# A change to a kernel

A Trainium2 kernel in raw Bass. Each change is traced through the code before it is run; then its result is given, and at the end why.

## The inputs

From the reference program:

~~~python
D_MODEL = 1024
BATCH = 1
SEQ = 256
DEPTH = 2
CHUNK = 64
HG_HEADS = 4
HG_DK = 128
HG_W = HG_HEADS * HG_DK
RET_HEADS = 4
RET_DK = 128
RET_DV = 256
RET_QK = RET_HEADS * RET_DK
RET_V = RET_HEADS * RET_DV
ML_HEADS = 4
ML_DK = 128
ML_DV = 256
ML_QK = ML_HEADS * ML_DK
ML_V = ML_HEADS * ML_DV
CONV_W = 4
D_FF = 4 * D_MODEL
EPS = 1e-6
GATE_CAP = 15.0
ROPE_BASE = 10000.0
N_EVEN = (DEPTH + 1) // 2
N_ODD = DEPTH // 2
EVEN_IN = 4 * HG_W + 2 * RET_QK + 2 * RET_V
EVEN_OUT = HG_W + RET_V
ODD_IN = 2 * ML_QK + 2 * ML_V + 2 * ML_HEADS
DEPTH_2 = 1
N_HEADS = 8
HEAD_DIM = 128
ATTN_WIDTH = N_HEADS * HEAD_DIM
CONV_WIDTH = 1024
CONV_K = 3
MOBA_BLOCK = 256
MOBA_TOPK = 3
Q_CHUNK = 8
N_BUCKETS = 32
MAX_DISTANCE = 128
IN_WIDTHS = (ATTN_WIDTH, ATTN_WIDTH, ATTN_WIDTH, ATTN_WIDTH,
             CONV_WIDTH, CONV_WIDTH, CONV_WIDTH, CONV_WIDTH,
             D_MODEL, D_MODEL)
IN_COLS = sum(IN_WIDTHS)
IN_OFFSETS = tuple(int(o) for o in np.cumsum(IN_WIDTHS)[:-1])
def setup_inputs(seed=0):
    out = dict(first_inputs(seed))
    for name, value in second_inputs(seed + 1).items():
        if name != "x":
            out[name + "_2"] = value
    return out
def setup_inputs(seed=0):
    import zlib
    import numpy as np
    out = dict(_drawn_inputs(seed))
    spreads = {}
    factors = {'hg_lower_bound': 2.934,
     'od_conv_b': 7.458,
     'norm_g_2': 8.0,
     'rel_bias_2': 64.0,
     'w_o_attn_2': 3.774}
    for name, (base, spread) in spreads.items():
        noise = np.random.default_rng([zlib.crc32(name.encode()), seed]).standard_normal(out[name].shape)
        drawn = base * np.exp(spread * noise) if base else spread * noise
        out[name] = __import__('jax').numpy.asarray(drawn.astype(out[name].dtype))
    for name, factor in factors.items():
        out[name] = (out[name] * factor).astype(out[name].dtype)
    return out
~~~

## The kernel

This version passes the check below. Parts that the changes do not touch are left out, as marked.

~~~python
from contextlib import ExitStack
import numpy as np
import concourse.bass as bass
from concourse import mybir
F32 = mybir.dt.float32
F32R = mybir.dt.float32r
U8 = mybir.dt.uint8
ALU = mybir.AluOpType
ACT = mybir.ActivationFunctionType
AX_X = mybir.AxisListType.X
P = 128
D = 1024
SEQ = 256
KT = D // P
TT = SEQ // P
CHUNK = 64
HEADS = 4
DK = 128
# ... lines 19 to 25 left out
UCOLS = 256
UELEMS = KT * UCOLS
RING = 4
AHEAD = 3
# ... lines 30 to 38 left out
LEVELS = (64, 32, 16, 8, 4, 2, 1)
R_NORM = 0
# ... lines 41 to 44 left out
ROWS1 = 121
R2_C, R2_NORM, R2_BADA, R2_CONVW = 0, 8, 16, 40
ROWS2 = 64
def shape_tables():
    f32 = np.float32
    tbl = np.zeros((P, T_END), f32)
    half = P // 2
# ... lines 52 to 72 left out
    masks = np.zeros((P, len(LEVELS) + 1, P), f32)
# ... lines 74 to 81 left out
QK_ORDER = (0, 2, 1, 3)
ML_SCORES = (2, 3, 7, 2)
def weight_units():
    us = []
    def cols(w, c0, n, role):
        us.extend(("F", w, 0, c0 + UCOLS * i, role, i) for i in range(n // UCOLS))
    def wide(w, c0, n, role, first=0):
# ... lines 89 to 113 left out
        for role, c0 in (("cc", 5120), ("cx", 6144), ("cb", 4096), ("cg", 7168)):
# ... lines 115 to 132 left out
UNITS = weight_units()
NU = len(UNITS)
SLABS = {"F": KT, "C": KT, "T": 4, "B": 2}
# ... lines 136 to 154 left out
    elif _role in UPS:
# ... lines 156 to 180 left out
def at(role, i=0):
    return next(u for u, it in enumerate(UNITS) if it[4] == role and it[5] == i)
# ... lines 183 to 196 left out
SPLIT_OF, LOW_OF, _low = {}, {}, {"dve": 0, "ada": 0}
# ... lines 198 to 205 left out
def build(nc, a, out):
    ctx = ExitStack()
    with ctx:
# ... lines 209 to 215 left out
        raw = place("raw", (P, RING, UELEMS), F32)
        wh = place("wh", (P, RING, UELEMS), F32R)
# ... lines 218 to 231 left out
        h_back = place("h_back", (P, 2, KT, P), F32R, arena_at + 4 * 7168)
        tables = place("tables", (P, 1792), F32)
        masks_at = cursor[0]
        masks = place("masks", (P, 9, P), U8)
        bias = place("bias", (P, ATT_HEADS, SEQ), F32, masks_at - 7168)
        wh_end = place("wh_end", (P, UELEMS), F32R, masks_at - 7168)
        ident = place("ident", (P, P), F32)
        col1 = place("col1", (P, ROWS1), F32)
        col2 = place("col2", (P, ROWS2), F32)
        wg = place("wg", (P, KT, 8), F32)
        mod = place("mod", (P, 24), F32)
# ... lines 243 to 247 left out
        rs = place("rs", (P, 32), F32)
# ... lines 249 to 262 left out
        sm = place("sm", (P, 2, 2), F32)
        assert cursor[0] <= nc.sbuf_usable_end, (cursor[0], nc.sbuf_usable_end)
        PS = [ctx.enter_context(nc.psum_tensor(f"bank{i}", [P, 512], F32)) for i in range(8)]
# ... lines 266 to 274 stand in the diff
            "conv gmm gz gcap gsp gbm g gT M Mb fls fl warg w msc ms mout mvar msd mc y_ml qk "
            "wide c_prod c_gated cg_act ag_act u asc lg mxn gle aexp p tr pt aout aout_v mcm merged acc_free4 acc_free5 d_gain "
            "fin_x fin_ssq fin_b fin_sd fin_rs fin_g fin_act fin_dve"
        ).split()
        S = {n: ctx.enter_context(nc.semaphore("s_" + n)) for n in names}
        raw_sem = [S["raw0"], S["raw1"], S["raw2"], S["raw3"]]
# ... lines 281 to 283 left out
        def view(lo, *dims):
            v = ar[:, lo:lo + int(np.prod(dims))]
            if len(dims) == 1:
                return v
            if len(dims) == 2:
                return v.rearrange("p (a b) -> p a b", a=dims[0])
            return v.rearrange("p (a b c) -> p a b c", a=dims[0], b=dims[1])
# ... lines 291 to 293 left out
        g_qk = view(0, HEADS, 2, SEQ)
# ... lines 295 to 326 left out
        work_t = wf.rearrange("p (t d) -> p t d", t=TT)
        hh, hl = hx[:, :, 0, :], hx[:, :, 1, :]
# ... lines 329 to 349 left out
        def x_bank(k):
            return PS[4 + k // 2][:, (k % 2) * SEQ:(k % 2 + 1) * SEQ]
# ... lines 352 to 356 left out
            return 4 * (n - 1) + 2 * t + half + 1
        def tokens(t):
            return slice(t * P, (t + 1) * P)
# ... lines 360 to 365 stand in the diff
            return at("cc") - 1 + (3 * h) // 2
        def acc(t, half):
            return PS[4 + 2 * t + half]
# ... lines 369 to 410 left out
        def wait_evac(eng, u, t=None):
            eng.wait_ge(S["evac_act"] if EVAC[UNITS[u][4]] == "act" else S["evac_dve"], EVAC_AT[u, t])
# ... lines 413 to 415 left out
        def wait_used(eng, u):
            eng.wait_ge(S["used"], u + 1 - sum(kind == "C" for kind, *_ in UNITS[:u + 1]))
# ... lines 418 to 421 left out
        def unit_src(u):
            kind, w, r0, c0, _, _ = UNITS[u]
            n, cols = P * SLABS[kind], UELEMS // SLABS[kind]
            return a[w][r0:r0 + n, c0:c0 + cols].rearrange("(k p) c -> p k c", p=P)
        def part(t, u):
            if u in OWN and t is not raw:
                if u == OWN[0]:
                    return hx_flat[:, 0:UELEMS] if t is wh else hx_flat[:, UELEMS:2 * UELEMS]
                return (wh_end if t is wh else wl_end)[:, :]
            return t[:, u % RING, :]
        def slot(t, u):
            return part(t, u).rearrange("p (k c) -> p k c", k=SLABS[UNITS[u][0]])
        def wait_home(eng, u):
            if u in OWN:
                wait_used(eng, last_of("ma"))
                eng.wait_ge(S["lg"], ATT_HEADS)
                eng.wait_ge(S["p"], ATT_HEADS)
# ... lines 439 to 444 stand in the diff
            return PS[PAIR_OF[u][g]]
        def wide_home(u, g):
# ... lines 447 to 462 left out
        def _(eng):
            eng.dma_start(x[:, 0, :], a["x"][0:P, :]).then_inc(S["d_x0"], 16)
            eng.dma_start(x[:, 1, :], a["x"][P:2 * P, :]).then_inc(S["d_x1"], 16)
            for u in range(NU):
# ... lines 467 to 478 left out
                if u == at("mv"):
                    eng.wait_ge(S["y_ret"], 2)
                    eng.dma_start(tables[:, 0:384], a["tbl"][:, T_CAUSAL:T_CAUSAL + 384]).then_inc(S["d_causal"], 16)
                for n, (v, i) in enumerate((("up0", 3), ("up0", 8), ("up1", 3), ("up1", 8))):
                    if u == at(v, i):
                        if n % 2 == 0:
                            eng.wait_ge(S["yl_turn"], turn_count(n, len(TURNS[n]) - 1))
                        else:
                            eng.wait_ge(S["x_n"], 4 * n)
# ... lines 488 to 490 left out
                if u == at("aq", 1):
                    eng.wait_ge(S["mod"], 12)
                    eng.dma_start(gate_dram.rearrange("o (k p) -> p (o k)", p=P), mod[:, 16:24],
                                  allow_slow_non_contiguous=True).then_inc(S["d_gate"], 16)
                if u == at("out5"):
                    eng.wait_ge(S["aout"], ATT_HEADS)
                    eng.wait_ge(S["d_gate"], 16)
                    eng.dma_start(fin_gate, gate_dram.broadcast_to([P, D])).then_inc(S["d_gain"], 16)
                    eng.dma_start(fin_gain, a["final_gain"].broadcast_to([P, D])).then_inc(S["d_gain"], 16)
                if u == at("av"):
# ... lines 501 to 503 left out
                    src = scratch_dram
                    eng.dma_start(bias[:, :, :], bass.AP(tensor=src.tensor, offset=src.offset,
# ... lines 506 to 515 stand in the diff
                for half, done in enumerate((S["fin_act"], S["fin_dve"])):
                    if (t, half) != (1, 0):
                        eng.wait_ge(done, t + 1)
# ... lines 519 to 521 left out
        def _(eng):
            def mm(o, l, r, start, stop):
                return eng.matmul(o, l, r, start=start, stop=stop, skip_group_check=True)
            def a_first(u):
                def both(w, h, k, first=False, last=False):
# ... lines 527 to 547 stand in the diff
            def t_first(u, n):
                if n not in LATE:
                    x_turn(n, 0)
                for t in range(TT):
                    dst = PS[t][:, :]
                    wait_bank(eng, u, t)
                    for k in range(KT):
                        v = u + k // 4
                        if t == 0 and k % 4 == 0:
                            eng.wait_ge(S["hi"], SPLIT_OF[v] + 1)
                            wait_low(eng, v)
                        eng.wait_ge(S["hh"], h_count(n, t, k))
                        mm(dst, hh[:, k, tokens(t)], slot(wh, v)[:, k % 4, :], k == 0, False)
                        mm(dst, hh[:, k, tokens(t)], slot(wl, v)[:, k % 4, :], False, False)
                    for k in range(KT):
# ... lines 563 to 565 left out
                        eng.wait_ge(S["hl"], h_count(n, t, k))
                        m = mm(dst, hl[:, k, tokens(t)], slot(wh, v)[:, k % 4, :], False, k == KT - 1)
                        if (t, k) == (1, 3):
                            m.then_inc(S["used"], 1)
                    m.then_inc(S["t0"] if t == 0 else S["used"], 1)
# ... lines 571 to 588 left out
            def f_up(u):
                layer, i = UPS.index(UNITS[u][4]), UNITS[u][5]
                for turn_of, one in enumerate((high_part, low_part) if i % 2 == 0 else (low_part, high_part)):
                    for g in range(2):
# ... lines 593 to 600 left out
                        if turn_of == 1:
                            m.then_inc(S["used" if g else "up_half"], 1)
            def f_wide(u):
# ... lines 604 to 610 left out
                for turn_of, one in enumerate((high_part, low_part) if n % 2 == 0 else (low_part, high_part)):
                    if turn_of == 1 and u in LOW_LAST:
                        wait_low(eng, u)
                    for g in range(2):
                        m = one(wide_bank(u, g), u, g, turn_of == 0)
                m.then_inc(S["used"], 1)
# ... lines 617 to 627 stand in the diff
                        m = mm(o[:, g * SEQ:(g + 1) * SEQ], w_lo[:, k, g * P:(g + 1) * P], hh[:, k, :], False, k == KT - 1)
                m.then_inc(S["used"], 1)
            def f_forward(u):
                w_hi, w_lo, o = slot(wh, u), slot(wl, u), bank(u)
                wait_bank(eng, u, BANK_OF[u])
                for g in range(2):
                    for k in range(KT):
                        c, dst = slice(g * P, (g + 1) * P), o[:, g * SEQ:(g + 1) * SEQ]
# ... lines 636 to 638 left out
                        if (g, k) == (1, KT - 1):
                            m.then_inc(S["used"], 1)
                        if u == at("mqk"):
                            gate_product(KT * g + k)
            def t_forward(u):
                k0 = 4 * (UNITS[u][5] % 2)
                w_hi, w_lo = slot(wh, u), slot(wl, u)
                for t in range(TT):
                    if k0 == 0:
                        wait_bank(eng, u, t)
                    c, dst = slice(t * P, (t + 1) * P), PS[t][:, :]
                    h_hi, h_lo = hh[:, :, c], hl[:, :, c]
                    if t == 1 and UNITS[u][4] == "hi":
                        eng.wait_ge(S["h_back"], 2)
# ... lines 653 to 663 left out
            def b_part(u, t, half, first, last):
                role, i = UNITS[u][4:]
                w_hi, w_lo = slot(wh, u), slot(wl, u)
# ... lines 667 to 701 left out
            def b_last():
                first = at("out6")
                for t in range(TT):
                    eng.wait_ge(S["yl6"], 2 * t + 2)
                    for half in range(2):
                        if (t, half) == (1, 1):
                            continue
                        for u in range(first, NU):
                            if (t, half) == (0, 0):
                                eng.wait_ge(S["hi"], SPLIT_OF[u] + 1)
# ... lines 712 to 716 left out
                for piece in range(2):
                    for u in range(first, NU):
                        m = b_piece(u, piece, u == first, u == NU - 1)
                        if piece == 1:
                            m.then_inc(S["used"], 1)
                    if piece == 0:
                        m.then_inc(S["piece"], 1)
            def b_piece(u, piece, first, last):
                i, dst = UNITS[u][5], end_piece(piece)
                for k in range(2):
                    w_hi, w_lo = slot(wh, u)[:, k, end_columns(piece)], slot(wl, u)[:, k, end_columns(piece)]
                    y_hi, y_lo = yh[:, 2 * i + k, P:2 * P], yl[:, 2 * i + k, P:2 * P]
                    mm(dst, y_hi, w_hi, first and k == 0, False)
                    mm(dst, y_hi, w_lo, False, False)
                    m = mm(dst, y_lo, w_hi, False, last and k == 1)
                return m
            def x_turn(n, t):
                for k in range(KT):
                    if k % 4 == 0:
# ... lines 736 to 761 stand in the diff
                eng.wait_ge(S["d_small"], 16 * 3)
                eng.transpose(PS[3][:, SEQ:SEQ + ROWS2], rows2[0:ROWS2, :], ident[0:ROWS2, 0:ROWS2])
                mm(PS[3][0:ATT_HEADS, 0:SEQ], rel_in, onehot, True, True).then_inc(S["colsT"], 1)
            def level_scores(i):
                half, lv = items[i]
                dst = PS[2 + i % 2]
# ... lines 768 to 780 left out
            def gated_out():
                eng.wait_ge(S["pred"], len(items))
                for t in range(TT):
                    for h in range(HEADS):
                        dst, d = PS[2 + t][:, h * DK:(h + 1) * DK], slice(h * DK, (h + 1) * DK)
# ... lines 786 to 890 left out
            for u in range(NU):
                kind, _, _, _, role, i = UNITS[u]
                if u == at("out6"):
# ... lines 894 to 900 stand in the diff
                if u in SECOND:
                    pass
                elif role in WIDE:
                    f_wide(u)
                elif u in LOW_LAST:
                    f_low_last(u)
                elif u in GROUP_AT:
# ... lines 908 to 981 left out
        def _(eng):
            steps = [0]
            def link(ins):
                steps[0] += 1
                ins.then_inc(S["step_dve"], 1)
                eng.wait_ge(S["step_dve"], steps[0])
            def tt(o, x, y, op):
                return eng.tensor_tensor(o, x, y, op)
            def ts(o, x, c1, c2, op0, op1=ALU.bypass):
                return eng.tensor_scalar(o, x, c1, c2, op0, op1)
            def stt(o, x, c, y, op0, op1):
                return eng.scalar_tensor_tensor(out=o, in0=x, scalar=c, in1=y, op0=op0, op1=op1)
            def split(u):
                eng.wait_ge(raw_sem[u % RING], 16 * (u // RING + 1))
                eng.wait_ge(S["hi"], SPLIT_OF[u] + 1)
                wait_home(eng, u)
                tt(part(wl, u), part(raw, u), part(wh, u).bitcast(F32),
                   ALU.subtract).then_inc(S["lo_dve"], 1)
            def mod_rows(u):
                eng.wait_ge(raw_sem[u % RING], 16 * (u // RING + 1))
# ... lines 1002 to 1004 left out
                if i >= 2:
                    eng.wait_ge(S["ada_sum"], i - 1)
                w, o = slot(raw, u), mod_part(i)
                link(ts(o, w[:, 0, :], cf[:, 0:1], None, ALU.mult))
                for k in range(1, KT - 1):
                    link(stt(o, w[:, k, :], cf[:, k:k + 1], o, ALU.mult, ALU.add))
                stt(o, w[:, KT - 1, :], cf[:, KT - 1:KT], o, ALU.mult, ALU.add).then_inc(S["lo_ada"], 1)
            def gain(n, g):
                if n < 4:
                    c = R_NORM + 32 * (n // 2) + 16 * (n % 2) + g
                    return col1[:, c:c + 1]
                return gs[:, g:g + 1]
# ... lines 1017 to 1042 stand in the diff
            def x_new(p, t, last_gain):
                eng.wait_ge(S["ysd"], 2 * p + t + 1)
                link(last_gain)
                link(eng.reciprocal(rs[:, 2 + t:3 + t], sd[:, 2 + t:3 + t]))
                for half in range(2):
                    stt(x[:, t, half_of(half)], yg[:, t, half_of(half)], rs[:, 2 + t:3 + t], x[:, t, half_of(half)],
                        ALU.mult, ALU.add).then_inc(S["x_n"], 1)
            def x_scaled(n, t):
                link(x_root(n, t))
                for half in range(2):
                    ts(work_t[:, t, half_of(half)], x[:, t, half_of(half)], rs[:, t:t + 1], None, ALU.mult).then_inc(S["x_w"], 1)
            def h_low(n, t, part):
                eng.wait_ge(S["hh"], h_count(n, t, 4 * part + 3))
                if n in LATE:
                    for k in range(4 * part, 4 * part + 4):
                        stt(hl[:, k, tokens(t)], x_half(t, k), gain(n, k), hh[:, k, tokens(t)].bitcast(F32), ALU.mult,
                            ALU.subtract).then_inc(S["hl"], 1)
                else:
# ... lines 1061 to 1064 left out
                    tt(hl[:, c, tokens(t)], h_shift[:, c, tokens(t)], hh[:, c, tokens(t)].bitcast(F32),
                       ALU.subtract).then_inc(S["hl"], 4)
            def hand_over(n, u):
# ... lines 1068 to 1094 left out
                if n == 2:
                    eng.wait_ge(S["hl"], h_count(n, 1, KT - 1))
                    tt(work[:, :, :], hh[:, :, :].bitcast(F32), hl[:, :, :].bitcast(F32), ALU.add).then_inc(S["wk"], 1)
            eng.memset(ones[:, :], 1.0).then_inc(S["const"], 1)
            eng.memset(eps[:, :], EPS).then_inc(S["const"], 1)
# ... lines 1100 to 1102 left out
            def lower_columns():
                link(tt(lbs[:, 2, :], low[0], low[1], ALU.max))
                link(tt(lbs[:, 2, :], lbs[:, 2, :], low[2], ALU.max))
                for r in range(3):
                    tt(lb[:, r, :], low[r], lbs[:, 2, :], ALU.subtract).then_inc(S["low"], 1)
            def small_columns():
                eng.wait_ge(S["colsT"], 2)
                tensor(col2[:, :], PS[3][:, SEQ:SEQ + ROWS2]).then_inc(S["cols"], 1)
                tensor(u_row[:, P - 1:P - 1 + SEQ], PS[3][0:ATT_HEADS, 0:SEQ]).then_inc(S["u"], 1)
            prenorm_first()
            def rope(u):
                i, which = UNITS[u][5], 0 if UNITS[u][4] == "rq" else 1
                dst = r_qk[:, 2 * i:2 * i + 2, which, :]
                j, swapped = rope_at(u)
                ps = bank(u)[:, :].rearrange("p (h t) -> p h t", h=2)
                def both(x):
# ... lines 1119 to 1124 stand in the diff
                tt(dst, dst, swapped, ALU.add).then_inc(S["rope"], 1)
            def conv_taps(u):
                i = UNITS[u][5]
                pair = QK_ORDER[i]
                ps = m_raw[:, i, :, :]
                wait_evac(eng, u)
                link(tt(ps, ps, x_rms(2), ALU.mult))
# ... lines 1132 to 1288 left out
            def before(u):
# ... lines 1290 to 1347 left out
                if u == at("mog"):
                    ml_probs(2)
                    ml_probs(3)
                    for g in range(2):
                        pair, part = m_s[:, 2 * g:2 * g + 2, :], den_part(g).rearrange("p (h t) -> p h t", h=2)
                        eng.wait_ge(S["ms"], 2 * g + 2)
                        tensor(part[:, :, 0:P], pair[:, :, 0:P]).then_inc(S["den_fold"], 1)
# ... lines 1355 to 1395 left out
            for u in range(-AHEAD, NU):
# ... lines 1397 to 1409 left out
                if u == at("hq"):
# ... lines 1411 to 1413 left out
                    for h in range(HEADS):
                        c = slice(h * SEQ, (h + 1) * SEQ)
                        m = eng.tensor_tensor_scan(g_b[:, c], reset, g_lf[:, c], 0.0, ALU.mult, ALU.add)
                    m.then_inc(S["b"], 1)
                    eng.wait_ge(S["b"], 1)
                if u == at("hq", 1):
                    small_columns()
                for s in splits_at(u)[u in GROUP_AT:]:
                    if s == 0:
                        continue
                    if split_by(s) == "dve":
                        split(s)
                    if split_by(s) == "ada":
                        mod_rows(s)
                if u == at("out6"):
# ... lines 1429 to 1434 stand in the diff
                    tensor(masks[:, 0:8, :].rearrange("p l t -> p (l t)"), mask_rows).then_inc(S["masks"], 1)
                if u == -1:
                    eng.wait_ge(S["lowe"], 1)
                    link(tt(lbs[:, 2, :], lb[:, 0, :], lb[:, 1, :], ALU.add))
                    link(tt(lbs[:, 2, :], lbs[:, 2, :], lb[:, 2, :], ALU.add))
                    link(eng.reciprocal(lbs[:, 3, :], lbs[:, 2, :]))
                    link(tt(lbs[:, 0, :], lb[:, 0, :], lbs[:, 3, :], ALU.mult))
                    link(ts(lbs[:, 1, :], lbs[:, 0, :], -1.0, 1.0, ALU.mult, ALU.add))
# ... lines 1443 to 1446 left out
                for j, v in enumerate((at("mqk", 1), at("mqk", 2), at("mqk", 3), at("mv", 2))):
                    if u == v:
                        conv_taps(at("mqk", j))
                if UNITS[u - 1][4] == "cg":
                    c = UNITS[u - 1][5]
                    eng.wait_ge(S["c_gated"], c + 1)
# ... lines 1453 to 1458 stand in the diff
                    rope(u)
                elif role == "ada":
                    eng.wait_ge(S["ada_sum"], i + 1)
                    c = slice(2 * i, 2 * i + 2)
                    total = mod_total(i).rearrange("p (g f) -> p g f", g=2)
                    link(tt(total, total, ident[:, :].unsqueeze(1).broadcast_to([P, 2, P]), ALU.mult))
                    link(eng.tensor_reduce(mod[:, c], total, AX_X, ALU.add))
                    tt(mod[:, c], mod[:, c], col2[:, R2_BADA + 2 * i:R2_BADA + 2 * i + 2], ALU.add).then_inc(S["mod"], 1)
                    if i == 7:
                        eng.wait_ge(S["mod"], 8)
                        link(stt(gs[:, :], mod[:, KT:2 * KT], 1.0, col2[:, R2_NORM:R2_NORM + KT], ALU.add, ALU.mult))
                elif role in ("up0", "up1"):
                    def halves(t):
                        return t.rearrange("p (g t) -> p g t", g=2)
                    for g in range(2):
# ... lines 1474 to 1476 left out
                        tt(up_home(i)[:, c], o[:, 0:SEQ], up_home(i)[:, c], ALU.add).then_inc(S["up_sum"], 1)
                    eng.wait_ge(S["up_sum"], n + 1)
                    stt(halves(up_home(i)), halves(up_home(i)), 0.0, x_rms(1 if role == "up0" else 3),
                        ALU.max, ALU.mult).then_inc(S["evac_dve"], 1)
# ... lines 1481 to 1559 left out
        def _(eng):
            def act(o, x, f, **more):
                return eng.activation(o, x, f, **more)
            def high(u):
                eng.wait_ge(raw_sem[u % RING], 16 * (u // RING + 1))
                wait_home(eng, u)
                eng.copy(part(wh, u), part(raw, u)).then_inc(S["hi"], 1)
            def root(o, stat, n):
                return act(o, stat, ACT.Sqrt, scale=1.0 / n, bias=eps[:, 0:1])
            def squares(o, x, col, done):
                act(o, x, ACT.Square, accum_out=st[:, col:col + 1]).then_inc(done, 1)
            def x_root(n, t):
                squares(junk_x[:, t, :], x[:, t, :], 4 + t, S["x_ssq"])
                eng.wait_ge(S["x_ssq"], 2 * n + t + 1)
                root(sd[:, t:t + 1], st[:, 4 + t:5 + t], D).then_inc(S["x_sd"], 1)
            def x_root_halves(n):
                eng.wait_ge(S["x_n"], x_count(n, 0, 0))
                squares(junk_x[:, 0, half_of(0)], x[:, 0, half_of(0)], 24, S["x_hsq"])
                eng.wait_ge(S["x_hsq"], 1)
                act(st[:, 26:27], st[:, 24:25], ACT.Identity, scale=1.0 / D, bias=eps[:, 0:1]).then_inc(S["x_hb"], 1)
                eng.wait_ge(S["x_n"], x_count(n, 0, 1))
                squares(junk_x[:, 0, half_of(1)], x[:, 0, half_of(1)], 25, S["x_ssq"])
# ... lines 1582 to 1604 stand in the diff
                if half == 0:
                    eng.wait_ge(S["ysq"], 4 * p + 2 * t + 1)
                    act(st[:, 8 + t:9 + t], st[:, 2 * t:2 * t + 1], ACT.Identity, scale=1.0 / D,
# ... lines 1608 to 1613 left out
            def h_high(n, t):
                for k in range(KT):
                    if k % 4 == 0:
                        eng.wait_ge(S["x_t"], 4 * n + 2 * t + k // 4 + 1)
# ... lines 1618 to 1622 left out
                    m.then_inc(S["hh"], 1)
# ... lines 1624 to 1656 left out
            def turn_high(p, j):
                bank_j, blocks = turned(p, j)
                eng.wait_ge(S["turn"], turn_count(p, j))
                act(blocks_of(yh, blocks), bank_j.rearrange("p (k t) -> p k t", k=2), ACT.Copy,
                    scale=turn_gain(p, j)).then_inc(S["yh"], 1)
# ... lines 1662 to 1687 left out
            def hidden_high(u):
# ... lines 1689 to 1694 left out
                eng.copy(flat2(yh, i % RING), up_home(i)).then_inc(S["yh"], 1)
            def gate_silu(i):
                wait_evac(eng, at("ag", i))
                pair = a_g[:, 2 * i:2 * i + 2, :]
                act(pair, pair, ACT.Silu).then_inc(S["ag_act"], 1)
            def t_evac(u, t):
# ... lines 1701 to 1711 left out
                if SECOND.get(u) in LATE:
                    eng.wait_ge(S["x_rs"], 2 * (SECOND[u] - 1) + t + 1)
                x_in = PS[t][:, :]
                if role in ("uw0", "uw1"):
                    m = act(wf[:, half_of(t)], x_in, ACT.Relu, scale=rs[:, t:t + 1])
                else:
                    dst = {"hi": g_v, "hgate": g_gate, "rv": r_v, "rgate": r_gate, "mv": m_v, "mog": m_og, "av": a_v,
# ... lines 1719 to 1725 stand in the diff
                        m = act(o, x_in, ACT.Sigmoid, scale=rs[:, t:t + 1])
                    elif role in ("mc", "ma"):
                        m = act(o, x_in, ACT.Sigmoid)
                    else:
                        m = eng.copy(o, x_in)
                m.then_inc(S["evac_act"], 1)
            def before(u):
# ... lines 1733 to 1788 left out
                for h in range(ATT_HEADS):
                    if u == a_unit(h) + 4:
# ... lines 1791 to 1793 left out
                        eng.copy(wf[:, 768 + 384 * (h % 2):768 + 384 * (h % 2 + 1)], PS[4][:, 0:384]).then_inc(S["pt"], 1)
# ... lines 1795 to 1801 left out
            for u in range(-AHEAD, NU):
# ... lines 1803 to 1805 left out
                    t_evac(u + 1, 0)
                if u in SECOND:
                    t_evac(u, 1)
                if u == at("out6"):
                    merged_high(0)
                for s in splits_at(u)[u in GROUP_AT:]:
                    if s in SPLIT_OF and s >= 2 and u not in (0, at("hq"), at("hq", 1)):
                        high(s)
                if u == at("out6"):
                    merged_high(1)
                if u == -1:
                    eng.wait_ge(S["low"], 3)
                    act(lb[:, :, :], lb[:, :, :], ACT.Exp).then_inc(S["lowe"], 1)
# ... lines 1819 to 1821 left out
                if u == at("hi", 1):
# ... lines 1823 to 1830 left out
                if UNITS[u - 1][4] == "cg":
                    wait_evac(eng, u - 1)
                    act(c_t, c_t, ACT.Silu).then_inc(S["cg_act"], 1)
                if UNITS[u - 1][4] == "ag":
                    gate_silu(UNITS[u - 1][5])
                ps = bank(u)[:, :] if UNITS[u][0] == "F" and role not in UPS + WIDE else None
# ... lines 1837 to 1848 stand in the diff
                        act(cf[:, :], col2[:, R2_C:R2_C + KT], ACT.Silu).then_inc(S["c_act"], 1)
                elif role in ("uw0", "uw1") and u in SECOND:
                    for t in range(TT):
                        wait_evac(eng, u, t)
                        act(wf[:, half_of(t)], wf[:, half_of(t)], ACT.Square).then_inc(S["sq"], 1)
                elif UNITS[u][0] == "T" and i % 2 == 1 and u not in SECOND:
                    for t in range(u == at("hi", 1), TT):
                        t_evac(u, t)
                elif role in ("rq", "rk"):
# ... lines 1858 to 1862 left out
                    for lo, hi in ((0, half), (half, 0)):
                        eng.copy(swapped[lo:lo + half], pair[hi:hi + half]).then_inc(S["swap"], 1)
# ... lines 1865 to 1892 left out
            for t in range(TT):
# ... lines 1894 to 1916 left out
                act(fin_t[:, t, half_of(0)], fin_p[:, t, half_of(0)], ACT.Copy,
                    scale=rs[:, 8 + t:9 + t]).then_inc(S["fin_act"], 1)
# ... lines 1919 to 1934 left out
                eng.tensor_copy(h_back[:, part, :, :], h[:, :, 2 * P - 1:P - 1:-1].bitcast(F32)).then_inc(S["h_back"], 1)
# ... lines 1936 to 1980 left out
~~~

## The check

Each version is built for the chip and then run in the instruction-level simulator with its race detector on. The run must end, and the outputs must be finite and agree with the reference within bounds. A version can fail by a data race, a semaphore race, a deadlock, NaN or inf, wrong values, a read of memory that it has not written, or a refusal by the build. The simulator fills memory that was never written with NaN and refuses most reads of bytes that still belong to an earlier tile.

## Change 1, to the kernel above

~~~diff
--- before.py
+++ after.py
@@ -266,9 +266,9 @@
         scratch_dram = nc.dram_tensor("bias_scratch", (ATT_HEADS, 384), F32, kind="Internal").ap()
         gate_dram = nc.dram_tensor("gate_scratch", (1, D), F32, kind="Internal").ap()
         names = (
-            "raw0 raw1 raw2 raw3 raw_half hi hi_half lo_half lo_dve used evac_act evac_dve "
+            "raw0 raw1 raw2 raw3 raw_q0 raw_q1 raw_q2 raw_h0 hi hi_piece hi_half lo_piece lo_dve used evac_act evac_dve "
             "up_half up_low up_sum x_row x_hsq x_hb d_x0 d_x1 d_rows d_small d_tables d_causal d_wg d_u d_bias d_out d_grow d_gate piece fin_c "
-            "const d_masks masks cols colsT step_dve lo_ada mod x_ssq x_sd x_rs den_fold den_sum x_own x_w x_n x_t ada_sum h_back hh hl hpart wk hturn "
+            "const d_masks masks cols colsT step_dve lo_ada mod x_ssq x_sd x_rs den_fold den_sum x_own x_w x_n x_t ada_sum h_back hh hl hpart h_scaled x_rs0 x_bc0 wk hturn "
             "ysq yb ysd yh yl_pool yl_dve yl6 acc mturn "
             "low lowe c_act f lf k_hg b diff e z smm pred hout t0 "
             "swap rope rmm rdec rout msq esq esd ers y_ret y_hg turn yl_turn y_src sq "
@@ -360,6 +360,7 @@
         LATE = (1, 2, 3)
         x_row = {1: view(10240, SEQ), 2: tables[:, 384:384 + SEQ], 3: view(10240, SEQ)}
         row_part = view(10496, SEQ)
+        x_row0, back_pick = view(4096, SEQ), view(4352, P)
         def x_rms(n):
             return x_row[n].unsqueeze(1).broadcast_to([P, 2, SEQ])
         def a_unit(h):
@@ -439,6 +440,11 @@
                 eng.wait_ge(S["pt"], ATT_HEADS)
             elif u >= RING:
                 wait_used(eng, u - RING)
+        def pieces_landed(u):
+            return (S["raw_q0"], S["raw_q1"], S["raw_q2"], raw_sem[0]) if u == 0 else (S["raw_h0"], raw_sem[1])
+        def piece_of(u, n):
+            w = KT // len(pieces_landed(u))
+            return slice(w * n, w * n + w)
         def bank(u):
             return PS[BANK_OF[u]]
         def wide_bank(u, g):
@@ -506,10 +512,10 @@
                                                          ap=[[1, P], [384, ATT_HEADS], [1, SEQ]])).then_inc(S["d_bias"], 16)
                 if u >= RING:
                     wait_low(eng, u - RING)
-                if u == 0:
-                    for half, landed in enumerate((S["raw_half"], raw_sem[0])):
-                        c = slice(4 * half, 4 * half + 4)
-                        eng.dma_start(slot(raw, 0)[:, c, :], unit_src(0)[:, c, :]).then_inc(landed, 16)
+                if u < 2:
+                    for n, landed in enumerate(pieces_landed(u)):
+                        c = piece_of(u, n)
+                        eng.dma_start(slot(raw, u)[:, c, :], unit_src(u)[:, c, :]).then_inc(landed, 16)
                 else:
                     eng.dma_start(slot(raw, u), unit_src(u)).then_inc(raw_sem[u % RING], 16)
             for t in range(TT):
@@ -527,21 +533,21 @@
                     for g in range(2):
                         m = mm(bank(u)[:, g * SEQ:(g + 1) * SEQ], w[:, k, g * P:(g + 1) * P], h[:, k, :], first and g == 0, last)
                     return m
-                for half in range(2):
-                    if half == 0:
-                        eng.wait_ge(S["hi_half"], 1)
+                for n in range(4):
+                    if n < 3:
+                        eng.wait_ge(S["hi_piece"], n + 1)
                     else:
                         eng.wait_ge(S["hi"], SPLIT_OF[u] + 1)
-                    for k in range(4 * half, 4 * half + 4):
+                    for k in range(2 * n, 2 * n + 2):
                         eng.wait_ge(S["hh"], k + 1)
                         both(slot(wh, u), hh, k, first=k == 0)
-                    if half == 0:
-                        eng.wait_ge(S["lo_half"], 1)
+                    if n < 3:
+                        eng.wait_ge(S["lo_piece"], n + 1)
                     else:
                         wait_low(eng, u)
-                    for k in range(4 * half, 4 * half + 4):
+                    for k in range(2 * n, 2 * n + 2):
                         both(slot(wl, u), hh, k)
-                    for k in range(4 * half, 4 * half + 4):
+                    for k in range(2 * n, 2 * n + 2):
                         eng.wait_ge(S["hl"], k + 1)
                         m = both(slot(wh, u), hl, k, last=k == KT - 1)
                 m.then_inc(S["used"], 1)
@@ -617,11 +623,17 @@
             def f_low_last(u):
                 w_hi, w_lo, o = slot(wh, u), slot(wl, u), bank(u)
                 wait_bank(eng, u, BANK_OF[u])
-                for g in range(2):
-                    for k in range(KT):
-                        c, dst = slice(g * P, (g + 1) * P), o[:, g * SEQ:(g + 1) * SEQ]
-                        mm(dst, w_hi[:, k, c], hh[:, k, :], (g, k) == (0, 0), False)
-                        mm(dst, w_hi[:, k, c], hl[:, k, :], False, False)
+                for n in range(2):
+                    if n == 0:
+                        eng.wait_ge(S["hi_half"], 1)
+                    else:
+                        eng.wait_ge(S["hi"], SPLIT_OF[u] + 1)
+                    for g in range(2):
+                        for k in range(4 * n, 4 * n + 4):
+                            c, dst = slice(g * P, (g + 1) * P), o[:, g * SEQ:(g + 1) * SEQ]
+                            mm(dst, w_hi[:, k, c], hh[:, k, :], (g, k) == (0, 0), False)
+                            mm(dst, w_hi[:, k, c], hl[:, k, :], False, False)
+                root_spread()
                 wait_low(eng, u)
                 for g in range(2):
                     for k in range(KT):
@@ -736,26 +748,30 @@
                         if n in LATE:
                             eng.wait_ge(S["x_n"], x_count(n, t, k // 4))
                         else:
-                            eng.wait_ge(S["x_w"], TT + 2 * t + k // 4 + 1)
+                            eng.wait_ge(S["x_w"], 2 * t + k // 4 + 1)
                     src = x if n in LATE else work_t
                     m = eng.transpose(x_half(t, k), src[:, t, k * P:(k + 1) * P], ident[:, :])
                     if k % 4 == 3:
                         m.then_inc(S["x_t"], 1)
             def x_turn_first():
                 for t in range(TT):
-                    eng.wait_ge(S["x_w"], t + 1)
+                    eng.wait_ge((S["d_x0"], S["d_x1"])[t], 16)
                     for k in range(KT):
-                        m = eng.transpose(x_bank(k)[:, t * P:(t + 1) * P], work_t[:, t, k * P:(k + 1) * P], ident[:, :])
+                        m = eng.transpose(x_bank(k)[:, t * P:(t + 1) * P], x[:, t, k * P:(k + 1) * P], ident[:, :])
                         if t == 1 and k % 2 == 1:
                             m.then_inc(S["x_t"], 1)
+            def root_spread():
+                eng.wait_ge(S["x_rs0"], 2)
+                for t in range(TT):
+                    m = mm(PS[7][:, tokens(t)], rs[:, t:t + 1].broadcast_to([P, P]), ident[:, :], True, True)
+                m.then_inc(S["x_bc0"], 1)
             def idle_products(n):
                 for _ in range(n):
                     mm(PS[1][:, 0:SEQ], ones[:, 0:1].broadcast_to([P, P]), ones[:, 0:1].broadcast_to([P, SEQ]), True, True)
             eng.wait_ge(S["const"], 1)
-            idle_products(8)
+            idle_products(4)
             eng.wait_ge(S["d_rows"], 32)
             eng.transpose(PS[2][:, 0:ROWS1], rows1[0:ROWS1, :], ident[0:ROWS1, 0:ROWS1]).then_inc(S["colsT"], 1)
-            idle_products(3)
             x_turn_first()
             eng.wait_ge(S["const"], 2)
             def small_turn():
@@ -894,7 +910,7 @@
                     b_last()
                 if role == "out6":
                     continue
-                if kind != "C" and u != 0:
+                if kind != "C" and u > 1:
                     eng.wait_ge(S["hi"], SPLIT_OF[u] + 1)
                 if u not in NORM_AT and u not in LOW_LAST and kind != "C":
                     wait_low(eng, u)
@@ -1017,26 +1033,38 @@
             def x_root(n, t):
                 eng.wait_ge(S["x_sd"], 2 * n + t + 1)
                 return eng.reciprocal(rs[:, t:t + 1], sd[:, t:t + 1])
-            def split_half(half):
-                c = slice(half * UELEMS // 2, (half + 1) * UELEMS // 2)
-                eng.wait_ge(S["raw_half"] if half == 0 else raw_sem[0], 16)
-                eng.wait_ge(S["hi_half"] if half == 0 else S["hi"], 1)
+            def split_piece(n):
+                c = slice(n * UELEMS // 4, (n + 1) * UELEMS // 4)
+                eng.wait_ge(pieces_landed(0)[n], 16)
+                if n < 3:
+                    eng.wait_ge(S["hi_piece"], n + 1)
+                else:
+                    eng.wait_ge(S["hi"], 1)
                 tt(part(wl, 0)[:, c], part(raw, 0)[:, c], part(wh, 0)[:, c].bitcast(F32),
-                   ALU.subtract).then_inc(S["lo_half"] if half == 0 else S["lo_dve"], 1)
+                   ALU.subtract).then_inc(S["lo_piece"] if n < 3 else S["lo_dve"], 1)
             def prenorm_first():
-                for t in range(TT):
-                    link(x_root(0, t))
-                    ts(work_t[:, t, :], x[:, t, :], rs[:, t:t + 1], None, ALU.mult).then_inc(S["x_w"], 1)
-                    if t == 0:
-                        eng.wait_ge(S["colsT"], 1)
-                        tensor(col1[:, :], PS[2][:, 0:ROWS1]).then_inc(S["cols"], 1)
-                for half in range(2):
-                    split_half(half)
-                    for k in range(4 * half, 4 * half + 4):
-                        if k % 2 == 0:
-                            eng.wait_ge(S["hh"], k + 2)
+                eng.wait_ge(S["colsT"], 1)
+                tensor(col1[:, :], PS[2][:, 0:ROWS1]).then_inc(S["cols"], 1)
+                eng.wait_ge(S["cols"], 1)
+                for n in range(4):
+                    split_piece(n)
+                    eng.wait_ge(S["hh"], 2 * n + 2)
+                    for k in (2 * n, 2 * n + 1):
                         stt(hl[:, k, :], x_bank(k), gain(0, k), hh[:, k, :].bitcast(F32), ALU.mult,
                             ALU.subtract).then_inc(S["hl"], 1)
+                x_root(0, 0).then_inc(S["x_rs0"], 1)
+            def h_scaled(u):
+                role, i = UNITS[u][4:]
+                wait_used(eng, u)
+                tt(g_qk[:, 2 * i:2 * i + 2, 1 if role == "hf" else 0, :], bank(u)[:, :].rearrange("p (h t) -> p h t", h=2),
+                   x_row0.unsqueeze(1).broadcast_to([P, 2, SEQ]), ALU.mult).then_inc(S["h_scaled"], 1)
+            def first_root_row():
+                x_root(0, 1).then_inc(S["x_rs0"], 1)
+                eng.wait_ge(S["x_bc0"], 1)
+                link(tensor(x_row0, PS[7][:, 0:SEQ]))
+            def root_back():
+                link(tt(back_pick, ident[:, :], x_row0[:, SEQ - 1:P - 1:-1], ALU.mult))
+                link(eng.tensor_reduce(rs[:, 24:25], back_pick, AX_X, ALU.add))
             def y_gain(p, t, half):
                 eng.wait_ge(S["ysq"], 4 * p + 2 * t + half + 1)
                 return tt(yg[:, t, half_of(half)], acc(t, half)[:, :], grow[:, half_of(half)], ALU.mult)
@@ -1119,6 +1147,8 @@
                     return x.unsqueeze(1).broadcast_to([P, 2, SEQ])
                 if j == 0:
                     eng.wait_ge(S["d_tables"], 16)
+                    turns = tables[:, 0:2 * SEQ].rearrange("p (c t) -> p c t", c=2)
+                    link(tt(turns, turns, both(x_row0), ALU.mult))
                 eng.wait_ge(S["swap"], 2 * j + 2)
                 tt(dst, ps, both(cosT), ALU.mult).then_inc(S["evac_dve"], 1)
                 link(tt(swapped, swapped, both(sinT), ALU.mult))
@@ -1429,6 +1459,10 @@
                     merged_low(1)
                 if u == -AHEAD:
                     lower_columns()
+                if u == -2:
+                    first_root_row()
+                    h_scaled(0)
+                    root_back()
                 if u == at("hi", 1):
                     eng.wait_ge(S["d_masks"], 16)
                     tensor(masks[:, 8, :], mask_rows[:, 8 * P - 1:7 * P - 1:-1])
@@ -1453,6 +1487,8 @@
                     eng.wait_ge(S["cg_act"], c + 1)
                     pair = c_y[:, 2 * c:2 * c + 2, :].rearrange("p k t -> p (k t)")
                     tt(pair, pair, c_t, ALU.mult).then_inc(S["y_src"], 1)
+                if role in ("hf", "hq") and u != 0:
+                    h_scaled(u)
                 if role in ("rq", "rk"):
                     wait_used(eng, u)
                 if role in ("rq", "rk"):
@@ -1582,23 +1618,25 @@
                 eng.wait_ge(S["x_ssq"], 2 * n + 1)
                 eng.wait_ge(S["x_hb"], 1)
                 act(sd[:, 0:1], st[:, 25:26], ACT.Sqrt, scale=1.0 / D, bias=st[:, 26:27]).then_inc(S["x_sd"], 1)
-            def high_half(half):
-                c = slice(half * UELEMS // 2, (half + 1) * UELEMS // 2)
-                eng.wait_ge(S["raw_half"] if half == 0 else raw_sem[0], 16)
-                eng.copy(part(wh, 0)[:, c], part(raw, 0)[:, c]).then_inc(S["hi_half"] if half == 0 else S["hi"], 1)
+            def high_piece(u, n):
+                of = len(pieces_landed(u))
+                c = slice(n * UELEMS // of, (n + 1) * UELEMS // of)
+                eng.wait_ge(pieces_landed(u)[n], 16)
+                done = S["hi"] if n == of - 1 else S["hi_piece"] if u == 0 else S["hi_half"]
+                eng.copy(part(wh, u)[:, c], part(raw, u)[:, c]).then_inc(done, 1)
             def prenorm_first():
-                for t in range(TT):
-                    eng.wait_ge((S["d_x0"], S["d_x1"])[t], 16)
-                    x_root(0, t)
-                high_half(0)
+                eng.wait_ge(S["d_x0"], 16)
+                x_root(0, 0)
                 eng.wait_ge(S["cols"], 1)
-                for k in range(KT):
-                    if k == 4:
-                        high_half(1)
-                    if k % 2 == 0:
-                        eng.wait_ge(S["x_t"], k // 2 + 1)
-                    act(hh[:, k, :], x_bank(k), ACT.Copy, scale=col1[:, R_NORM + k:R_NORM + k + 1]).then_inc(S["hh"], 1)
-                high(1)
+                for n in range(4):
+                    high_piece(0, n)
+                    eng.wait_ge(S["x_t"], n + 1)
+                    for k in (2 * n, 2 * n + 1):
+                        act(hh[:, k, :], x_bank(k), ACT.Copy, scale=col1[:, R_NORM + k:R_NORM + k + 1]).then_inc(S["hh"], 1)
+                high_piece(1, 0)
+                high_piece(1, 1)
+                eng.wait_ge(S["d_x1"], 16)
+                x_root(0, 1)
             def y_squares(p, t, half):
                 wait_acc(eng, p, t, half)
                 squares(junk_y[:, 2 * t + half, :], acc(t, half)[:, :], 2 * t + half, S["ysq"])
@@ -1719,7 +1757,10 @@
                            "mc": o_mc, "ma": merged}[role]
                     o = dst[:, t, half_of(i // 2)]
                     if role in ("hgate", "rgate"):
-                        m = act(o, x_in, ACT.Silu)
+                        m = act(o, x_in, ACT.Silu, scale=rs[:, t:t + 1])
+                    elif role in ("hi", "rv"):
+                        c = 24 if (role, t) == ("hi", 1) else t
+                        m = act(o, x_in, ACT.Copy, scale=rs[:, c:c + 1])
                     elif role == "mv":
                         m = act(o, x_in, ACT.Copy, scale=rs[:, t:t + 1])
                     elif role == "mog":
@@ -1837,12 +1878,16 @@
                 pair = ps.rearrange("p (h t) -> p h t", h=2) if ps is not None else None
                 if ps is not None and EVAC[role] == "act":
                     wait_used(eng, u)
+                if role in ("hf", "hq"):
+                    eng.wait_ge(S["h_scaled"], u + 1)
                 if role == "hf":
-                    act(g_qk[:, 2 * i:2 * i + 2, 1, :], pair, ACT.Sigmoid).then_inc(S["evac_act"], 1)
+                    f = g_qk[:, 2 * i:2 * i + 2, 1, :]
+                    act(f, f, ACT.Sigmoid).then_inc(S["evac_act"], 1)
                     if i == 0:
                         high(AHEAD)
                 elif role == "hq":
-                    act(g_qk[:, 2 * i:2 * i + 2, 0, :], pair, ACT.Silu).then_inc(S["evac_act"], 1)
+                    q = g_qk[:, 2 * i:2 * i + 2, 0, :]
+                    act(q, q, ACT.Silu).then_inc(S["evac_act"], 1)
                     high(u + AHEAD)
                     if i == 1:
                         eng.wait_ge(S["cols"], 2)
~~~

### Trace

1. The hunks, in order.
 - names: `raw_half` and `lo_half` go; `raw_q0..2`, `raw_h0`, `hi_piece`, `lo_piece`, `h_scaled`, `x_rs0`, `x_bc0` come in (net +7).
 - `x_row0` (arena 4096, 256 wide) and `back_pick` (4352, 128 wide) appear.
 - `pieces_landed` and `piece_of`: unit 0 in four pieces, unit 1 in two.
 - Sync queue: the DMAs of units 0 and 1 go out by pieces.
 - `a_first`: four pieces of two slabs instead of two of four.
 - `f_low_last`: high halves gated by `hi_half` and `hi`; `root_spread()` before the low part.
 - PE: `x_w` counts lose TT; `x_turn_first` transposes raw `x`; `root_spread` writes PS[7]; fewer idle products.
 - PE loop: the `hi` wait is skipped for u = 0 and 1.
 - VectorE: `split_piece`, a new `prenorm_first`, `h_scaled`, `first_root_row`, `root_back` (rs column 24).
 - VectorE: the rope tables are multiplied by the root.
 - VectorE loop: root and `h_scaled(0)` at u == -2; `h_scaled(u)` for other hf and hq units.
 - ScalarE: `high_piece` and a new `prenorm_first`.
 - ScalarE `t_evac`: row scales for hi, rv, hgate, rgate.
 - ScalarE loop: hf and hq wait for `h_scaled`, then work in place on `g_qk`.

2. Names and space. The printed names come to roughly 165, against the 256 semaphores that the Trainium skill's overview page gives a NeuronCore, of which some are reserved. The two views lie in the existing arena, so nothing grows. `g_qk` covers 0..2047, clear of 4096. Other arena owners at 4096..4479 are among left-out lines.

3. Piece DMAs. For u = 0, w = 8/4 = 2, slices 0:2, 2:4, 4:6, 6:8, the first three on their own semaphores and the last on `raw_sem[0]`. For u = 1, w = 4, on `raw_h0` then `raw_sem[1]`. Could `raw_sem[1]` at 16 be taken for all of unit 1 while its first half is in flight? `split(1)` also waits `hi` >= 2, which `high_piece(1, 1)` raises after `high_piece(1, 0)` waited `raw_h0`. That closes it.

4. Opening order. PE waits `d_rows`, transposes `rows1` and raises `colsT`; VectorE copies `col1` and raises `cols`. ScalarE does `x_root(0, 0)` after `d_x0`, then waits `cols`. PE transposes x after `d_x0` and `d_x1`, raising `x_t` to 4 (k = 1, 3, 5, 7 at t = 1). For n = 0: ScalarE raises `hi_piece` to 1, waits `x_t` >= 1, raises `hh` to 2. VectorE waits `hi_piece` >= 1, raises `lo_piece`, waits `hh` >= 2, raises `hl` to 2. At n = 3 the last piece goes through `hi` = 1 and `lo_dve` = 1, with `hh` = 8 and `hl` = 8. `a_first` waits on the same counts. No cycle here.

5. `x_w`. The old code raised it TT times in the first norm. Those increments are gone, and `x_turn` for n outside LATE now waits `2 * t + k // 4 + 1`, 1..4. `x_scaled` raises it twice for t = 0 and ScalarE raises it twice for t = 1, 4 in all. Closed.

6. PS[7] in `root_spread`. `x_bank(6)` and `x_bank(7)` lie in PS[7] and are read by ScalarE for `hh` and VectorE for `hl`. PE has waited `hl` >= 8 in `a_first`, and each `hl` followed its `hh`, so all those reads ended. Two products with start set write columns 0:128 and 128:256; the second clears bits, not data (the Trainium skill's PSUM page), and neither accumulates. Out[m, j] is the sum over p of rs[p] times ident[p, j], which is rs[j], as intended.

7. The root chain. `x_root(0, 0)` on VectorE raises `x_rs0` to 1. At u == -2 VectorE runs `split(1)` in the split loop, then `x_root(0, 1)` (needs `x_sd` >= 2, raised by ScalarE in its prologue), then waits `x_bc0`. PE in unit 1 waits `hi_half`, `hi` >= 2, then `x_rs0` >= 2, and raises `x_bc0` before `wait_low`. `h_scaled(0)` then needs `used` >= 1, given by `a_first`. `root_back` runs before any later `h_scaled`. This closes, and `h_scaled` >= 2 orders rs column 24 for the ScalarE reads that follow.

8. First trips of the loops with the new wait. ScalarE at u = 0 waits `h_scaled` >= 1 and then runs `high(AHEAD)`, that is `high(3)`. VectorE at u = 0 runs `split(3)`, which waits `hi` for unit 3. `h_scaled(0)` was issued already at u == -2, so ScalarE goes on and there is no cycle.

9. At u = 1 (hf 1, as `h_scaled >= u + 1` implies that hf and hq fill units 0..3), ScalarE runs `high(4)` in its split loop, since u = 1 is not in `(0, at("hq"), at("hq", 1))`. VectorE does `split(4)`, then `h_scaled(1)`. ScalarE then passes `h_scaled` >= 2. No cycle.

10. At u = at("hq") = 2, can the same order hold? ScalarE skips the split loop's `high` because of `u not in (0, at("hq"), at("hq", 1))`. Its hq branch now reads `eng.wait_ge(S["h_scaled"], u + 1)`, so 3, then `act(q, q, ACT.Silu)`, and only then `high(u + AHEAD)`, that is `high(5)`.

11. VectorE at u = 2 first meets `for s in splits_at(u)...: if split_by(s) == "dve": split(s)`. `split(5)` waits `eng.wait_ge(S["hi"], SPLIT_OF[u] + 1)`, which only `high(5)` reaches. `if role in ("hf", "hq") and u != 0: h_scaled(u)` stands later in the same iteration. So VectorE waits for `hi` from ScalarE, and ScalarE waits for `h_scaled` = 3 from VectorE.

12. Does something break that cycle? The `splits_at` body is left out, but u = 0 paired with `high(AHEAD)` and hq paired with `high(u + AHEAD)`, both excluded from the shared ScalarE loop, show that it yields u + 3. Unit 5 is split by `high`, so it is not an ada unit, and the low counters are only "dve" and "ada". The slice by `GROUP_AT` could drop a first entry only for a grouped unit, which the hq evacuation branch does not suggest. `h_scaled` is raised nowhere else. In the old code ScalarE read the bank itself after `used`, so it did not depend on VectorE there. The cycle stands.

13. Remaining places. The rope table product is chained by `link` after `d_tables`. The hi, rv and gate scales use `[P, 1]` rs operands, legal for ScalarE. These come after the stop.

14. Weighing: the opening, PS[7] and root chain close. The wait at hq closes a loop between ScalarE and VectorE on every schedule, since both queues issue in program order. The forecast is a hang at the first hq unit, with the splitting schedule in left-out lines as the only reserve.

Verdict before the run: it deadlocks (chance of passing: 7 in 100).

### Result

The version deadlocked.

~~~text
DeadlockException: Deadlock detected!
simulate(): machine quiescent with 33 timeline(s) still parked — deadlock:
  core 0 I-125: parked on SemWait { wait: SyncWait { sync_type: semaphore, id: 112, ant_name: Some("s_lo_dve"), wait_mode: sem_ge_imm, wait_value: Some(6), wait_reg: None }, receive_overhead_ns: 0 }
  core 0 I-6249: parked on SemWait { wait: SyncWait { sync_type: semaphore, id: 108, ant_name: Some("s_hi"), wait_mode: sem_ge_imm, wait_value: Some(6), wait_reg: None }, receive_overhead_ns: 11 }
  core 0 I-735: parked on SemWait { wait: SyncWait { sync_type: semaphore, id: 114, ant_name: Some("s_evac_act"), wait_mode: sem_ge_imm, wait_value: Some(3), wait_reg: None }, receive_overhead_ns: 29 }
  core 0 I-8370: parked on SemWait { wait: SyncWait { sync_type: semaphore, id: 158, ant_name: Some("s_h_scaled"), wait_mode: sem_ge_imm, wait_value: Some(3), wait_reg: None }, receive_overhead_ns: 8 }
~~~

## Trying a fix

Steps 10 to 12 found this. ScalarE is parked on `s_h_scaled` 3 before `high(5)`; VectorE's `split(5)` is parked on `s_hi` 6 before `h_scaled(2)`. The `s_lo_dve` 6 and `s_evac_act` 3 waits follow. Scaling ahead of `small_columns()` and the splits cures both hq units.

~~~diff
--- before.py
+++ after.py
@@ -1447,4 +1447,6 @@
                     m.then_inc(S["b"], 1)
                     eng.wait_ge(S["b"], 1)
+                if u > 0 and UNITS[u][4] in ("hf", "hq"):
+                    h_scaled(u)
                 if u == at("hq", 1):
                     small_columns()
@@ -1488,6 +1490,4 @@
                     pair = c_y[:, 2 * c:2 * c + 2, :].rearrange("p k t -> p (k t)")
                     tt(pair, pair, c_t, ALU.mult).then_inc(S["y_src"], 1)
-                if role in ("hf", "hq") and u != 0:
-                    h_scaled(u)
                 if role in ("rq", "rk"):
                     wait_used(eng, u)
~~~

At units 1 to 3 VectorE now needs only `used` for the current unit, whose weights were split in earlier iterations. It raises `h_scaled` before waiting for `hi` of unit u + 3, so ScalarE can finish and call `high`. Counts and order of scalings stay the same. The run should pass the first hq unit; later use of `x_row0`, the scaled rope tables and arena owners in left-out lines remains the main risk. Chance of passing: 77 in 100.

The patched version passed the check.

The run confirms that moving `h_scaled(u)` ahead of the splits cures the deadlock; no chip ran the patched version. "VectorE now needs only `used`" is too narrow: at unit 2 `eng.wait_ge(S["b"], 1)` also stands ahead, and so do left-out lines of the loop, whose waits cannot be read here. That the `s_lo_dve` and `s_evac_act` waits follow is likely, not shown. The splits now stand behind the scalings. Unit 1 did not need its move, and no run tested the place before `small_columns()` alone.

## Why change 1 failed

The rule comes from the code: an engine passes its waits in program order, so an increment must not stand behind a wait that depends on it. Before the change ScalarE read the hq bank itself after `wait_used`, with no wait on VectorE there, so `high(u + AHEAD)` was always reached. A chip would hang too (not run): the Trainium skill's hang-debugging page names unsatisfiable semaphore waits as a cause.

The trace in hindsight. Steps 10 and 11 decided it, and step 12 rightly found nothing that breaks the cycle.

Step 2 is false in "roughly 165": the printed list holds 152 names. The printed ids 108, 112, 114 and 158 match that order from 100, so the last would be 251, still within 256.

Steps 7, 8, 9, 11 and 12 rested on the left-out `splits_at` body, inferred as u + 3. The message supports this for unit 2, and with it the reading of the `GROUP_AT` slice there. The stop at that unit also shows that the opening and root chain of steps 4 and 7 ran through, and the patched version passed with both unchanged.

To carry over. When a change makes one engine wait for work newly moved to another, compare both engines' program order, within a loop trip and across trips: the new increment must not stand behind a wait that the first engine satisfies only after its new wait.
